# A change to a kernel

A Trainium2 kernel in raw Bass. Each change is traced through the code before it is run; then its result is given, and at the end why.

## The inputs

From the reference program:

~~~python
D_MODEL = 1024
BATCH = 1
SEQ = 512
DEPTH = 1
HEAD_DIM = 64
MIX_WIDTH = D_MODEL
A_WIDTH = D_MODEL // 4
A_HEADS = A_WIDTH // HEAD_DIM
A_DK = HEAD_DIM
A_DV = HEAD_DIM
B_WIDTH = D_MODEL // 2
B_BLOCKS = B_WIDTH // HEAD_DIM
B_CONV = 4
LRU_C = 8.0
C_WIDTH = MIX_WIDTH - A_WIDTH - B_WIDTH
C_HEADS = C_WIDTH // HEAD_DIM
C_DV = HEAD_DIM
C_DK = C_DV // 2
C_GATE_RANK = 16
C_GATE_NORM = 16.0
CHUNK = 64
D_FF = 2688
FFN_CONV = 3
EPS = 1e-6
F_FLOOR = 1e-20
IN_SIZES = (A_HEADS * A_DK, A_HEADS * A_DK, A_HEADS * A_DV, A_HEADS * A_DV,
            B_WIDTH, B_WIDTH,
            C_HEADS * C_DK, C_HEADS * C_DK, C_WIDTH, C_WIDTH, C_GATE_RANK)
IN_SPLITS = tuple(int(s) for s in np.cumsum(IN_SIZES)[:-1])
IN_COLS = int(sum(IN_SIZES))
DEPTH_2 = 2
Q_BLOCK = 128
N_MIXERS = 2
DIFF_HEADS = 8
DIFF_HEAD_DIM = D_MODEL // (2 * DIFF_HEADS)
SB_HEADS = 16
SB_HEAD_DIM = D_MODEL // SB_HEADS
N_GROUPS = 4
EXPERTS_PER_GROUP = 8
N_EXPERTS = N_GROUPS * EXPERTS_PER_GROUP
def setup_inputs(seed=0):
    out = dict(first_inputs(seed))
    for name, value in second_inputs(seed + 1).items():
        if name != "x":
            out[name + "_2"] = value
    return out
def setup_inputs(seed=0):
    import zlib
    import numpy as np
    out = dict(_drawn_inputs(seed))
    spreads = {}
    factors = {'rg_b_a': 4.77,
     'rg_b_x': 3.14,
     'gla_b_gate': 3.288,
     'gla_norm': 2.746,
     'norm1_g_2': 4.777,
     'norm2_g_2': 3.682,
     'diff_lambda_q2_2': 4.326,
     'diff_lambda_k2_2': 8.0,
     'diff_subln_g_2': 6.368,
     'router_group_b_2': 6.657,
     'router_expert_b_2': 7.187,
     'final_norm_g_2': 2.954}
    for name, (base, spread) in spreads.items():
        noise = np.random.default_rng([zlib.crc32(name.encode()), seed]).standard_normal(out[name].shape)
        drawn = base * np.exp(spread * noise) if base else spread * noise
        out[name] = jnp.asarray(drawn.astype(out[name].dtype))
    for name, factor in factors.items():
        out[name] = (out[name] * factor).astype(out[name].dtype)
    return out
~~~

## The kernel

This version passes the check below. Parts that the changes do not touch are left out, as marked.

~~~python
from contextlib import ExitStack, contextmanager
import concourse.bass as bass
from concourse import mybir
ALU = mybir.AluOpType
ACT = mybir.ActivationFunctionType
AX_X = mybir.AxisListType.X
F32 = mybir.dt.float32
I32 = mybir.dt.int32
U8 = mybir.dt.uint8
P = 128
T = 512
TT = T // P
D = 1024
KD = D // P
EPS = 1e-6
SUBLN_EPS = 1e-5
HEAD = 64
# ... lines 18 to 47 left out
class Chain:
# ... lines 49 to 54 left out
    def after(self, n):
        self.eng.wait_ge(self.sem, n)
# ... lines 57 to 68 left out
        self.slots, self.slot, self.before, self.held = list(range(RING)), [], [], {}
# ... lines 70 to 92 left out
        before = self.before[n]
# ... lines 94 to 97 left out
class Norm:
    def __init__(self, k, sems, counts, i, xn, apart):
        self.sems, self.counts, self.i, self.xn = sems, counts, i, xn
        self.banks = lambda tt: (k.ps[:, tt, :], k.ps[:, TT + tt, :]) if apart else (k.ps[:, 2 * tt, :], k.ps[:, 2 * tt + 1, :])
        self.ss, self.vr, self.rt, self.rstd = k.ss, k.vr, k.rt, k.rstd
    def after(self, eng, name, n):
        eng.wait_ge(self.sems[name], self.i * self.counts[name] + n)
NORM_COUNTS = {"sq": TT, "var": TT, "root": TT, "rstd_set": TT, "xn": TT, "turned": TT, "hT_act": TT, "hT_dve": TT}
ROW_NORM_COUNTS = {"sq": TT, "var": TT, "root": TT, "rstd_set": TT, "normed": TT}
def squares_scalar(act, k, s, tt, x_ready):
    x_ready(act, tt)
    col = slice(tt, tt + 1)
    act.activation(s.xn[:, tt, :], k.x[:, tt, :], ACT.Square, accum_out=s.ss[:, col]).then_inc(s.sems["sq"], 1)
    s.after(act, "var", tt + 1)
    act.activation(s.rt[:, col], s.vr[:, col], ACT.Sqrt).then_inc(s.sems["root"], 1)
def var_vector(dve, s, tt):
    col = slice(tt, tt + 1)
    s.after(dve, "sq", tt + 1)
    dve.tensor_scalar(s.vr[:, col], s.ss[:, col], 1.0 / D, EPS, ALU.mult, ALU.add).then_inc(s.sems["var"], 1)
def root_vector(dve, s, tt):
    col = slice(tt, tt + 1)
    s.after(dve, "root", tt + 1)
    dve.reciprocal(s.rstd[:, col], s.rt[:, col]).then_inc(s.sems["rstd_set"], 1)
    s.after(dve, "rstd_set", tt + 1)
# ... lines 122 to 124 left out
def scaled_vector(dve, k, s, tt):
    rstd_vector(dve, s, tt)
    dve.tensor_scalar(s.xn[:, tt, :], k.x[:, tt, :], s.rstd[:, tt:tt + 1], None, ALU.mult).then_inc(s.sems["xn"], 1)
def turn_tensor(pe, k, s, tt):
    s.after(pe, "xn", tt + 1)
    for c in range(KD):
        bank = s.banks(tt)[c // 4]
        mm = pe.transpose(bank[:, c % 4 * P:(c % 4 + 1) * P], s.xn[:, tt, c::KD], k.ident[:, :])
    mm.then_inc(s.sems["turned"], 1)
def turned_scalar(act, k, s, tt):
    s.after(act, "turned", tt + 1)
    for c in range(4, KD):
        ins = act.activation(k.hT[:, c, tt * P:(tt + 1) * P], s.banks(tt)[1][:, (c - 4) * P:(c - 3) * P], ACT.Identity,
                             bias=s.shift(c), scale=s.gain(c))
    ins.then_inc(s.sems["hT_act"], 1)
def turned_vector(dve, k, s, tt):
    s.after(dve, "turned", tt + 1)
    for c in range(4):
        ins = dve.tensor_scalar(k.hT[:, c, tt * P:(tt + 1) * P], s.banks(tt)[0][:, c * P:(c + 1) * P], s.gain(c), s.shift(c),
                                ALU.mult, ALU.add)
    ins.then_inc(s.sems["hT_dve"], 1)
def hT_ready(eng, s, tiles=TT):
    s.after(eng, "hT_act", tiles)
    s.after(eng, "hT_dve", tiles)
# ... lines 149 to 151 left out
def gained_vector(dve, k, s, tt, gain):
    dve.scalar_tensor_tensor(out=k.x[:, tt, :], in0=k.x[:, tt, :], scalar=s.rstd[:, tt:tt + 1], in1=gain,
                             op0=ALU.mult, op1=ALU.mult).then_inc(s.sems["normed"], 1)
def features(pe, out, w, cols, x, chunks=KD):
    for c in range(chunks):
        mm = pe.matmul(out, w[:, c, cols], x[:, c, :], start=(c == 0), stop=(c == chunks - 1))
    return mm
def tokens(pe, out, x, tt, w, chunks=KD):
    for c in range(chunks):
        mm = pe.matmul(out, x[:, c, tt * P:(tt + 1) * P], w[:, c, :], start=(c == 0), stop=(c == chunks - 1))
# ... lines 162 to 215 left out
def preps_for(unit):
    t, kind, i, _ = unit
# ... lines 218 to 238 left out
def first_block_tensor(pe, k):
# ... lines 240 to 348 left out
    for tt in range(TT):
# ... lines 350 to 363 left out
    def gate(j):
# ... lines 365 to 408 left out
    for tt in range(TT):
# ... lines 410 to 412 left out
        for tt in range(TT):
# ... lines 414 to 418 left out
    for tt in range(TT):
# ... lines 420 to 423 left out
def first_block_scalar(act, k):
# ... lines 425 to 469 left out
    def head_norm(ready, m):
# ... lines 471 to 473 left out
        act.activation(k.onorm[:, :, :].rearrange("p t c -> p (t c)"), k.ps[:, 2:4, :].rearrange("p b c -> p (b c)"), ACT.Square).then_inc(s.osq, 1)
        act.wait_ge(s.ovar, m + 1)
        act.activation(k.hrt[:, m, :], k.hvar[:, m, :], ACT.Sqrt).then_inc(s.oroot, 1)
# ... lines 477 to 479 left out
    act.activation(k.sp_e[:, :], k.sp_e[:, :], ACT.Exp, scale=-1.0).then_inc(s.par_act, 1)
# ... lines 481 to 498 left out
    def decay_gate():
# ... lines 500 to 502 left out
        act.activation(k.f2c, k.f2c, ACT.Exp, scale=-1.0).then_inc(s.par_act, 1)
        act.wait_ge(s.par_act, 6)
        act.activation(k.f2c, k.f2c, ACT.Ln, bias=k.one_col, scale=1.0).then_inc(s.ln_ready, 1)
    def decays(tiles):
        act.wait_ge(s.par_pool, 1)
        for t in tiles:
            act.activation(k.th(t), k.ga[:, t, :], ACT.Tanh, scale=k.sp8[:, t:t + 1]).then_inc(s.B_tanh, 1)
            act.wait_ge(s.B_tanh, t + 1)
            act.activation(k.ga[:, t, :], k.ga[:, t, :], ACT.Exp, scale=k.sp8n[:, t:t + 1]).then_inc(s.B_a, 1)
    def roots(tiles):
        for t in tiles:
            act.wait_ge(s.B_square, t + 1)
            act.activation(k.th(t), k.th(t), ACT.Sqrt).then_inc(s.B_sqrt, 1)
    empty(18)
    for n, (j, _) in enumerate(STEPS):
# ... lines 518 to 547 left out
def first_block_vector(dve, k, ch):
# ... lines 549 to 720 left out
    def head_sums(m):
        dve.wait_ge(s.osq, m + 1)
        sq = k.onorm[:, :, :].rearrange("p t (h d) -> p (t h) d", d=HEAD)
        ch.link(dve.tensor_reduce(k.hss[:, m, :], sq, AX_X, ALU.add))
        dve.tensor_scalar(k.hvar[:, m, :], k.hss[:, m, :], 1.0 / HEAD, EPS, ALU.mult, ALU.add).then_inc(s.ovar, 1)
    def head_scale(m, v, normed):
        dve.wait_ge(s.oroot, m + 1)
        sq = k.onorm[:, :, :].rearrange("p t (h d) -> p (t h) d", d=HEAD)
# ... lines 729 to 745 left out
    for tt in range(TT):
        dve.wait_ge(s.w_out_done, tt + 1)
        for half in range(2):
# ... lines 749 to 889 left out
def ffn_tensor(pe, k):
    s = k.s
    norm = k.norms[1]
# ... lines 893 to 936 left out
        half, r, sub = step // 4, step // 2 % 2, step % 2
# ... lines 938 to 973 left out
    for half in range(2):
# ... lines 975 to 977 left out
    for tt in range(TT):
# ... lines 979 to 1007 left out
    for half in range(2):
# ... lines 1009 to 1012 left out
def ffn_vector(dve, k, ch, a):
# ... lines 1014 to 1079 left out
    def spread(half):
        part = k.down_part.rearrange("p (u n) -> p u n", u=2)
        bank = lambda n: k.ps[:, (PRODUCTS.index(n) + 7 * half) % 8, :].rearrange("p (u n) -> p u n", u=2)
        x11, x12, x21, x22 = (x_part(half, rows, cols) for rows in range(2) for cols in range(2))
        add = lambda x, y: dve.tensor_tensor(x, x, y, ALU.add)
# ... lines 1085 to 1111 left out
    for tt in range(TT):
# ... lines 1113 to 1117 left out
        dve.wait_ge(k.row_norm.sems["normed"], tt + 1)
# ... lines 1119 to 1121 left out
        if tt:
            turned_vector(dve, k, k.norms[2], tt - 1)
    turned_vector(dve, k, k.norms[2], TT - 1)
# ... lines 1125 to 1140 left out
def qkv_blocks(w, second, first):
    low, high = slice(0, 4), slice(4, 8)
    return w[:, low, first], w[:, low, second], w[:, high, first], w[:, high, second]
def group_blocks(k, a, g):
    second, first = (slice(f % 4 * P, (f % 4 + 1) * P) for f in a.groups[g])
    return qkv_blocks(a.stream.view(feature_piece(a, a.groups[g][0])), second, first)
def value_blocks(k, a, v):
    return qkv_blocks(a.stream.view(a.first_piece + v), slice(256, 512), slice(0, 256))
# ... lines 1149 to 1155 left out
def single_feature(pe, k, a, f, bank):
    w = a.stream.view(feature_piece(a, f))
    return features(pe, k.ps[:, bank, :], w, slice(f % 4 * P, (f % 4 + 1) * P), k.hT)
def late_job(pe, k, a):
    single_feature(pe, k, a, 7, 7).then_inc(a.proj, 1)
def late_emptied_vector(dve, k, a):
    dve.wait_ge(a.proj, QKV_DONE[1])
    dve.tensor_scalar(k.q[:, 7, :], k.ps[:, 7, :], a.q_scale[7], None, ALU.mult).then_inc(a.evac, 1)
def activations(k):
    low, high = slice(0, 4), slice(4, 8)
# ... lines 1166 to 1173 left out
        mm = pe.matmul(value_bank(k, v, n)[:, tt * 256:(tt + 1) * 256], x[:, c, tt * P:(tt + 1) * P], w[:, c, :],
                       start=(tt == 0 and c == 0), stop=(c == 3), skip_group_check=True)
    return mm
def values_tensor(pe, k, a, tt, between=None):
    hT_ready(pe, a.norm, tt + 1)
# ... lines 1179 to 1187 left out
def values_late_tensor(pe, k, a, v, tiles, before=None, behind=None):
    mixed = {5: 1, 6: 2, 7: 3, 3: 4}
    summed = {5: 1, 6: 2, 4: 3, 7: 4}
    for n in VALUE_LATE:
# ... lines 1192 to 1201 left out
        for tt in tiles:
            if n in mixed:
                pe.wait_ge(a.mixed, a.mixed_at + 4 * tt + mixed[n])
            elif tt == 1:
                hT_ready(pe, a.norm)
            mm = value_product(pe, k, a, v, n, tt)
        if tiles[-1] == 1:
            mm.then_inc(a.proj if n == VALUE_LATE[-1] else a.prod, 1)
        if n == 4 and behind:
            behind()
def groups_tensor(pe, k, a):
    inputs = activations(k)
    for g in range(len(a.groups)):
        if g == a.single_before:
            pe.wait_ge(a.evac, a.evac_at + VALUE_EVACS + g - 1)
            single_feature(pe, k, a, 6, 6).then_inc(a.proj, 1)
# ... lines 1218 to 1222 left out
        for n in PRODUCTS:
# ... lines 1224 to 1231 left out
            if n == 7 and g == a.single_before:
                pe.wait_ge(a.proj_act, 4)
# ... lines 1234 to 1238 left out
            if n == PRODUCTS[-1]:
                mm.then_inc(a.proj, 1)
            elif n in (1, 6, 7):
                mm.then_inc(a.prod, 1)
def diff_qkv_tensor(pe, k, a):
    hT_ready(pe, a.norm, 2)
    values_tensor(pe, k, a, 0)
    turn_tensor(pe, k, a.norm, TT - 1)
    values_tensor(pe, k, a, 1)
    hT_ready(pe, a.norm, TT - 1)
# ... lines 1249 to 1252 left out
def sb_qkv_tensor(pe, k, a, t, cb):
    def third_placed():
        pe.wait_ge(cb.x_ready, TT - 1)
        placed_tensor(pe, k, t, cb, TT - 1, 4)
    turn_tensor(pe, k, a.norm, 0)
    placed_tensor(pe, k, t, cb, 2, 4)
    values_tensor(pe, k, a, 0, lambda: pe.wait_ge(cb.x_ready, 2))
    turn_tensor(pe, k, a.norm, 1)
    values_tensor(pe, k, a, 1, third_placed)
    turn_tensor(pe, k, a.norm, 2)
    hT_ready(pe, a.norm, TT - 1)
    values_late_tensor(pe, k, a, 0, (0,), lambda: pe.wait_ge(cb.x_ready, TT), lambda: turn_tensor(pe, k, a.norm, TT - 1))
# ... lines 1265 to 1271 left out
def groups_scalar(act, k, a):
    for g in range(len(a.groups)):
        if g == a.single_before:
            act.wait_ge(a.proj, group_done(a, g) - 1)
            act.mul(k.q[:, 6, :], k.ps[:, 6, :], a.q_scale[6]).then_inc(a.proj_act, 1)
# ... lines 1277 to 1280 left out
        if g and a.groups[g - 1][0] < 8:
            for f in a.groups[g - 1]:
                ins = act.mul(k.q[:, f, :], k.q[:, f, :], a.q_scale[f])
            ins.then_inc(a.proj_act, 1)
# ... lines 1285 to 1303 left out
def input_sum(dve, k, a, n, tt):
    low, high, own = slice(0, 4), slice(4, 8), slice(tt * P, (tt + 1) * P)
    first, last = own, slice((tt + 2) * P, (tt + 3) * P)
# ... lines 1307 to 1309 left out
    if n == 0:
        hT_ready(dve, a.norm, tt + 3)
# ... lines 1312 to 1321 left out
def value_parts(k, v):
    return [k.v[:, 2 * rows:2 * rows + 2, v * 512 + cols * 256:v * 512 + cols * 256 + 256] for rows in range(2) for cols in range(2)]
# ... lines 1324 to 1332 left out
def value_third_vector(dve, k, a, v, ch):
    _, x12, x21, x22 = value_parts(k, v)
# ... lines 1335 to 1340 left out
def value_last_vector(dve, k, a, v):
    x12 = value_parts(k, v)[1]
    dve.wait_ge(a.proj, v + 1)
# ... lines 1344 to 1358 left out
def group_sums_vector(dve, k, a, ch, g):
# ... lines 1360 to 1364 left out
    else:
        dve.wait_ge(a.proj, group_done(a, g - 2))
# ... lines 1367 to 1375 left out
def group_evacuated_vector(dve, k, a, ch, g):
# ... lines 1377 to 1391 left out
    dve.wait_ge(a.proj, group_done(a, g))
    dve.tensor_tensor(k.flat[:, a2:a2 + HALF_T], k.flat[:, a2:a2 + HALF_T], blocks[:, 7, :], ALU.subtract).then_inc(a.evac, 1)
    dve.wait_ge(a.evac, a.evac_at + VALUE_EVACS + g + 1)
def keep_clock(pe, k, bank, n):
    for _ in range(n):
        pe.matmul(k.ps[:, bank, 0:P], k.ident[:, :], k.ones[:, :], start=True, stop=True)
def out_proj_parts(pe, k, a, parts):
    for n in parts:
        c, tt, half = n // 4, n // 2 % 2, n % 2
# ... lines 1401 to 1403 left out
                a.stream.wait(pe, a.first_piece + 6 + piece)
        if n % 4 == 0:
            pe.wait_ge(a.oT_out, c + 1)
        mm = pe.matmul(k.ps[:, 2 * tt + half, :], k.oT[:, c, tt * P:(tt + 1) * P],
                       a.stream.view(a.first_piece + 6 + half)[:, c, :], start=(c == 0), stop=(c == KD - 1))
        if c == KD - 1 and half == 1:
            mm.then_inc(a.out, 1)
def out_proj_tensor(pe, k, a, m, begun=0):
    if not begun:
        for half in range(2):
            a.stream.wait(pe, a.first_piece + 6 + half)
    for tt in range(TT):
# ... lines 1416 to 1438 stand in the diff
        dve.wait_ge(a.gated, tt + 1)
# ... lines 1440 to 1455 stand in the diff
RSQRT_BITS = 1597463007.0
OUT_FRONT = {DIFF_UNITS + 2: range(0, 2), DIFF_UNITS + 3: range(2, 6), DIFF_UNITS + 4: range(6, 9), DIFF_UNITS + 8: range(9, 19)}
OUT_LAST = 19
NEWTON = 3
def diff_tensor(pe, k, a):
    def scores(i):
        h, qt = divmod(i, TT)
        if i >= 2:
            pe.wait_ge(a.biased, 2 * i - 2)
        for m in range(2):
            r = slice(m * HEAD, (m + 1) * HEAD)
            mm = pe.matmul(k.ps[:, 2 * (i % 2) + m, 0:(qt + 1) * P], k.q[r, h, qt * P:(qt + 1) * P],
                           k.k[r, h, 0:(qt + 1) * P], start=True, stop=True)
        mm.then_inc(a.scored, 1)
    def turn(i):
# ... lines 1471 to 1473 left out
        for kt in range(i % TT + 1):
            cols = slice(kt * P, (kt + 1) * P)
            mm = pe.transpose(k.ps[:, 4 + i % 2, cols], k.sm[i % TT][:, 0, cols], k.ident[:, :])
        mm.then_inc(a.turned, 1)
    def values(i):
        h, qt = divmod(i, TT)
        pe.wait_ge(a.turned_out, i + 1)
        if h >= 2 and qt == 0:
            pe.wait_ge(a.oT_out, h - 1)
# ... lines 1483 to 1485 left out
        mm.then_inc(a.valued, 1)
    def turn_head(h):
        pe.wait_ge(a.head_normed, h + 1)
        for tt in range(TT):
# ... lines 1490 to 1492 left out
    pe.wait_ge(a.proj_act, groups // 2)
# ... lines 1494 to 1509 left out
def diff_scalar(act, k, a):
    def exps(i):
        h, qt = divmod(i, TT)
        kw = (qt + 1) * P
        if h >= 3 and qt == 0:
            act.wait_ge(a.var, h - 2)
        for m in range(2):
            act.wait_ge(a.biased, 2 * i + m + 1)
            buf = k.sm[qt][:, m, 0:kw]
            total = k.first_sum[:, h % 3, qt:qt + 1] if m == 0 else k.second_sum[:, qt:qt + 1]
            act.activation(buf, buf, ACT.Exp, bias=k.nmax[:, i % 4, m:m + 1], scale=-1.0, accum_out=total).then_inc(a.exped, 1)
    def turned(i):
        kw = (i % TT + 1) * P
        act.wait_ge(a.turned, i + 1)
        if i >= 2:
            act.wait_ge(a.valued, i - 1)
        act.copy(k.aT[:, i % 2, 0:kw], k.ps[:, 4 + i % 2, 0:kw]).then_inc(a.turned_out, 1)
    def squares(h):
        act.wait_ge(a.valued, TT * h + TT)
        if h:
            act.wait_ge(a.var, h)
        act.activation(k.square, k.ps[:, 6 + h % 2, :], ACT.Square).then_inc(a.squared, 1)
    def head_out(h):
        act.wait_ge(a.head_turned, h + 1)
        act.activation(k.oT[:, h, :], k.ps[:, 6 + h % 2, :], ACT.Copy, scale=k.subln[:, 0:1]).then_inc(a.oT_out, 1)
# ... lines 1535 to 1543 left out
def diff_vector(dve, k, a, ch):
    def front(i):
        qt = i % TT
        kw = (qt + 1) * P
        dve.wait_ge(a.scored, i + 1)
# ... lines 1549 to 1554 left out
    def weigh(i):
        h, qt = divmod(i, TT)
        dve.wait_ge(a.exped, 2 * i + 2)
# ... lines 1558 to 1562 left out
    def variance(h):
        total, var, root = k.first_sum[:, h % 3, :], k.head_var, k.head_root
# ... lines 1565 to 1568 left out
        ch.link(dve.scalar_tensor_tensor(out=var, in0=total, scalar=SUBLN_EPS, in1=total, op0=ALU.mult, op1=ALU.mult))
        ch.link(dve.scalar_tensor_tensor(out=var, in0=k.head_ss, scalar=1.0 / P, in1=var, op0=ALU.mult, op1=ALU.add))
        if h:
            dve.wait_ge(a.head_normed, h)
        dve.tensor_scalar(root.bitcast(I32), var.bitcast(I32), -0.5, RSQRT_BITS, ALU.mult, ALU.add).then_inc(a.var, 1)
# ... lines 1574 to 1589 left out
def diff_gpsimd(pool, k, a):
    def newton(h):
        y, t, steps = k.head_root, k.head_step, 4 * NEWTON * h
        pool.wait_ge(a.var, h + 1)
# ... lines 1594 to 1604 left out
    for i in range(DIFF_STEPS):
        if i >= 9 and i % TT == 1:
            newton((i - 9) // TT)
        if i == DIFF_UNITS - 3:
            pool.wait_ge(a.scored, DIFF_UNITS)
# ... lines 1610 to 1618 left out
def sb_tile(kt, i, n=1):
    at = SB_AT[kt] + (i - kt) * P
    return slice(at, at + n * P)
def sb_tensor(pe, k, a):
    def scores(p):
        for c, (c0, _, tiles) in enumerate(SB_CHUNKS):
# ... lines 1625 to 1627 left out
            for kt in tiles:
                n = T - kt * P
                for h in range(2):
                    r = slice(h * HEAD, (h + 1) * HEAD)
                    out = k.ps[:, 2 * (i % 2) + h, SB_AT[kt] - c0:SB_AT[kt] - c0 + n]
                    mm = pe.matmul(out, k.k[r, p, kt * P:(kt + 1) * P], k.q[r, p, kt * P:T], start=True, stop=True)
            mm.then_inc(a.scored, 1)
    def sums(p):
        for h in range(2):
# ... lines 1637 to 1641 left out
            for c, (c0, n, _) in enumerate(SB_CHUNKS):
# ... lines 1643 to 1654 left out
    def values(p):
        if p:
            pe.wait_ge(a.oT_out, p)
        for h in range(2):
            pe.wait_ge(a.exped, 2 * p + h + 1)
# ... lines 1660 to 1664 left out
        mm.then_inc(a.valued, 1)
    groups = len(a.groups)
    pe.wait_ge(a.proj_act, groups // 2 + 1)
# ... lines 1668 to 1686 left out
def sb_scalar(act, k, a):
    def out(p):
        act.wait_ge(a.valued, p + 1)
        act.copy(k.oT[:, p, :], k.ps[:, 7, :]).then_inc(a.oT_out, 1)
    for p in range(SB_PAIRS + 1):
        if p >= 3:
            out(p - 3)
        if p < SB_PAIRS:
# ... lines 1695 to 1700 left out
            act.activation(log, log, ACT.Exp, scale=-1.0).then_inc(a.steps, 1)
            act.wait_ge(a.steps, 2 * p + 2)
            for h in range(2):
                act.activation(log[:, h, :], log[:, h, :], ACT.Ln, bias=k.one_col, scale=1.0).then_inc(a.logged, 1)
        if p >= 1:
            for h in range(2):
                z = k.z[:, (p - 1) % SB_AHEAD, h, :]
                act.wait_ge(a.added, 6 * (p - 1) + 3 * h + 3)
                act.activation(z, z, ACT.Exp).then_inc(a.exped, 1)
    for p in range(SB_PAIRS - 2, SB_PAIRS):
        out(p)
def sb_vector(dve, k, a):
    def mask(p):
        z = k.z[:, p % SB_AHEAD, :, :]
        if p >= SB_AHEAD:
            dve.wait_ge(a.valued, p - SB_AHEAD + 1)
        for c, (c0, n, tiles) in enumerate(SB_CHUNKS):
            i = 3 * p + c
            banks = k.ps[:, 2 * (i % 2):2 * (i % 2) + 2, :]
            dve.wait_ge(a.scored, i + 1)
# ... lines 1721 to 1735 left out
    def add(p):
        for h in range(2):
            for c, (c0, n, _) in enumerate(SB_CHUNKS):
# ... lines 1739 to 1754 left out
        sp, carry = k.log[h // 2 % 2][:, h % 2, :], k.carry[:, h % 4, :]
# ... lines 1756 to 1762 left out
def logits_tensor(pe, k, m, tt):
    hT_ready(pe, m.norm, tt + 1)
    if tt == 0:
        pe.wait_ge(m.router_landed, 64)
    for c in range(KD):
        mm = pe.matmul(k.ps[:, 2 * tt, 0:36], k.hT[:, c, tt * P:(tt + 1) * P], k.rw[:, c, :], start=(c == 0), stop=(c == KD - 1))
    mm.then_inc(m.logits, 1)
def router_tensor(pe, k, m):
# ... lines 1771 to 1774 left out
        mm = pe.matmul(rank[:, src + 1:TT + 1, :], k.ones[:, :], k.sel[:, src:src + 1, :].to_broadcast([P, TT - src, E]),
                       start=(src == 0), stop=(src == TT - 1), skip_group_check=True)
# ... lines 1777 to 1779 left out
    keep_clock(pe, k, 7, 28)
# ... lines 1781 to 1783 left out
        mm = pe.matmul(k.ps[:, 3, 0:2 * PAIRS], k.slot_hot[:, n, :], k.row_hot[:, n, :, :].rearrange("p v g -> p (v g)"),
                       start=(n == 0), stop=(n == 2 * TT - 1))
    mm.then_inc(m.tabled, 1)
    keep_clock(pe, k, 5, 12)
    pe.wait_ge(m.hot, 4)
    for n in range(2 * TT):
        mm = pe.matmul(k.ps[:, 7, 0:PAIRS], k.slot_hot[:, n, :], k.weight_hot[:, n, :], start=(n == 0), stop=(n == 2 * TT - 1))
    mm.then_inc(m.tabled, 1)
    keep_clock(pe, k, 5, 6)
def router_vector(dve, k, m, ch):
# ... lines 1794 to 1836 left out
    for tt in range(TT):
# ... lines 1838 to 1843 left out
    ch.after(n)
    for n, hot in enumerate(("hot1", "hot2")):
        done = ch.mark(dve.tensor_reduce(f("slot_f")[:, n * TT:(n + 1) * TT], f(hot), AX_X, ALU.add))
    ch.after(done)
# ... lines 1848 to 1857 left out
    for half in range(2):
        part = slice(half * TT, (half + 1) * TT)
# ... lines 1860 to 1899 left out
def moe_sync(sp, k, m, a, t):
# ... lines 1901 to 1904 left out
        n = SLOT_F // 2
        src = source[expert, :, :].rearrange("(p k) n -> p k n", k=chunks)[:, half * chunks // 2:(half + 1) * chunks // 2, :]
        sp.dma_start(dst[:, half * n:(half + 1) * n].rearrange("p (k n) -> p k n", k=chunks // 2), src).then_inc(landed, 16)
    def gate(pair, b, landed):
        weights(m.w_gate, moe_places(k, pair)[0][b], 2 * pair + b, landed)
    def up(pair, b, landed):
        weights(m.w_up, moe_places(k, pair)[1][b], 2 * pair + b, landed)
    def down(pair, b, landed):
        weights(m.w_down, moe_places(k, pair)[2][b], 2 * pair + b, landed)
    late = [a.stream.slot[a.first_piece + 6 + half] for half in range(2)]
    sp.wait_ge(a.proj, QKV_DONE[a.flip])
# ... lines 1916 to 1922 stand in the diff
            gate(0, slot, m.gate_landed)
        elif slot < 4:
# ... lines 1925 to 1931 stand in the diff
    sp.wait_ge(m.rows_stored, 16 * (TT - 1))
    sp.wait_ge(t.y_stored, 16)
    up(1, 0, m.up1_landed)
    places = moe_places(k, 1)
    for half in range(2):
        if half:
            sp.wait_ge(m.gated, 2)
        else:
            sp.wait_ge(m.half_gated, 1)
        half_weights(m.w_up, places[1][1], 3, KD, half, m.up1_landed)
        half_weights(m.w_down, places[2][0], 2, KH, half, m.down1_landed)
    sp.wait_ge(m.upped, 2)
    down(1, 1, m.down1_landed)
    gate(2, 0, m.gate_landed)
    sp.wait_ge(m.downed, 2)
    gate(2, 1, m.gate_landed)
    up(2, 0, m.up_landed)
    sp.wait_ge(m.gated, 3)
# ... lines 1950 to 1953 left out
    gate(3, 0, m.gate1_landed)
    sp.wait_ge(m.downed, 3)
    gate(3, 1, m.gate1_landed)
    up(3, 0, m.up1_landed)
    sp.wait_ge(m.gated, 4)
# ... lines 1959 to 1962 left out
    def later(i, gate_landed, up_landed, down_landed):
        experts = [sp.value_load(k.meta[0:1, bass.ds(i * 2 + 1 + b, 1)], min_val=0, max_val=E - 1) for b in range(2)]
        gates, ups, downs = moe_places(k, 0)
        sp.wait_ge(m.gated, i + 1)
        for b in range(2):
            weights(m.w_gate, gates[b], experts[b], gate_landed)
# ... lines 1969 to 1975 left out
    with sp.Fori(0, last - 4) as i:
        later(i + 4, m.gate_landed, m.up_landed, m.down_landed)
    later(last, m.gate1_landed, m.up1_landed, t.down_landed)
    sp.wait_ge(t.y_stored, last * 16 + 16)
    for tt in range(TT):
        src = t.y_rows.rearrange("(c t p) d -> p t c d", c=2, t=TT)[:, tt, :, :]
        sp.dma_start(k.yg[:, 2 * tt:2 * tt + 2, :], src).then_inc(t.loaded[tt], 16)
def moe_tensor(pe, k, m, t):
    halves = (slice(0, BLOCK), slice(BLOCK, P))
    def hidden(i, pair, gate_landed, up_landed, first=False):
# ... lines 1986 to 1993 left out
        for kind, (landed, done) in enumerate(((gate_landed, m.gated), (up_landed, m.upped))):
            pe.wait_ge(*landed)
            for c in range(KD):
                for b, slots in enumerate(halves):
# ... lines 1998 to 2002 left out
            mm.then_inc(done, 1)
# ... lines 2004 to 2011 left out
        for half in range(2):
            mm = down_half(pe, k, moe_places(k, pair)[2], half)
        mm.then_inc(m.downed, 1)
    for opened in (m.x_turned, m.gated, m.upped, m.downed, m.h_turned):
        pe.sem_inc(opened, 1)
    for pair in range(4):
        gate_landed, up_landed, down_landed = ((m.gate_landed, m.up_landed, m.down_landed),
# ... lines 2019 to 2021 left out
        hidden(pair, pair, (gate_landed, count), (up_landed, count + more), first=(pair == 0))
        results(pair, (down_landed, count + more))
    last = last_pair(pe, k, m)
    with pe.Fori(0, last - 4) as i:
        hidden(i + 4, 0, (m.gate_landed, i * 32 + 96), (m.up_landed, i * 32 + 96))
        results(0, (m.down_landed, i * 32 + 96))
    hidden(last, 0, (m.gate1_landed, 96), (m.up1_landed, 112))
def down_half(pe, k, downs, half):
    for c in range(KH):
        for b, slots in enumerate((slice(0, BLOCK), slice(BLOCK, P))):
# ... lines 2032 to 2035 left out
def moe_scalar(act, k, m):
    def pair(i):
        act.wait_ge(m.x_turned, i + 2)
        act.wait_ge(m.upped, i + 1)
        for c in range(KD // 2):
            ins = act.activation(k.xT[:, c, :], k.ps[:, 0, c * P:(c + 1) * P], ACT.Identity,
                                 bias=m.norm.shift(c), scale=m.norm.gain(c))
        ins.then_inc(m.xT_act, 1)
        act.wait_ge(m.gated, i + 2)
# ... lines 2045 to 2054 left out
def moe_vector(dve, k, m, a, t, ch):
    def hidden(i):
        dve.wait_ge(m.x_turned, i + 2)
        dve.wait_ge(m.upped, i + 1)
        for c in range(KD // 2, KD):
            ins = dve.tensor_scalar(k.xT[:, c, :], k.ps[:, 1, (c - 4) * P:(c - 3) * P], m.norm.gain(c), m.norm.shift(c),
# ... lines 2061 to 2072 left out
    for i in range(2):
        hidden(i)
        if i == 0:
            dve.wait_ge(a.gate_ready, 2)
# ... lines 2077 to 2083 left out
def last_slots_vector(dve, k, m, ch, last, whole):
    ch.mark(dve.tensor_copy(k.last_weight, k.slot_weight[:, bass.ds(last, 1)]))
    for tt in range(TT):
        done = ch.mark(dve.tensor_scalar(k.last_token[:, tt:tt + 1], k.slot_token[:, bass.ds(last, 1)], -float(tt * P), None, ALU.add))
    dve.wait_ge(m.hidden, last + 2)
    ch.after(done)
    for tt in range(TT):
        done = ch.mark(dve.tensor_scalar(k.last_hot[:, tt, :], k.count_up, k.last_token[:, tt:tt + 1], k.last_weight,
                                         ALU.is_equal, ALU.mult))
    for n, tt in enumerate(whole):
        for c in range(2):
            weight = k.weights[:, c * TT + tt:c * TT + tt + 1]
            done = ch.mark(dve.tensor_scalar(k.last_diag[:, 2 * n + c, :], k.ident[:, :], weight, None, ALU.mult))
    ch.after(done)
def last_results_tensor(pe, k, t, cb):
    pe.wait_ge(t.down_landed, 32)
    for half in range(2):
        down_half(pe, k, moe_places(k, 0)[2], half).then_inc(cb.halves, 1)
    pe.wait_ge(cb.ys_set, 2)
def placed_tensor(pe, k, t, cb, tt, bank):
# ... lines 2104 to 2106 left out
    for half in range(2):
        cols = slice(half * 512, (half + 1) * 512)
        out = k.ps[:, bank + half, :]
        mm = pe.matmul(out, k.last_hot[:, tt, :], k.ys[:, cols], start=True, stop=not whole)
        for c in range(2 * whole):
            mm = pe.matmul(out, k.last_diag[:, 2 * t.whole.index(tt) + c, :], k.yg[:, 2 * tt + c, cols], start=False, stop=(c == 1))
    mm.then_inc(cb.placed, 1)
def combine_vector(dve, k, t, cb, tt, choices=(0, 1)):
# ... lines 2115 to 2119 left out
def last_results_vector(dve, k, cb, half):
    dve.wait_ge(cb.halves, half + 1)
    cols = slice(half * 512, (half + 1) * 512)
    dve.tensor_tensor(k.ys[:, cols], k.ps[:, 5 + half, :], k.gate_m[:, cols], ALU.mult).then_inc(cb.ys_set, 1)
def placed_vector(dve, k, cb, tt, bank):
    dve.wait_ge(cb.placed, tt + 1)
    halves = k.x[:, tt, :].rearrange("p (h n) -> p h n", h=2)
    dve.tensor_tensor(halves, k.ps[:, bank:bank + 2, :], halves, ALU.add).then_inc(cb.x_ready, 1)
    dve.wait_ge(cb.x_ready, tt + 1)
# ... lines 2129 to 2139 left out
def moe_gpsimd(pool, k, m, t):
    for tt in range(TT):
        m.norm.after(pool, "xn", tt + 1)
        pool.dma_start(k.x_rows[tt * P:(tt + 1) * P, :], k.xn[:, tt, :])\
            .then_inc(m.rows_stored if tt + 1 < TT else t.y_stored, 16)
    pool.memset(k.xg, 0.0).then_inc(m.xg_clear, 1)
def moe_rows_gpsimd(pool, k, w, m, a, t, l):
# ... lines 2147 to 2158 left out
    if l == 1:
        gain = w["final_norm_g"].rearrange("(a d) -> a d", a=1).to_broadcast([P, D])
        pool.dma_start(k.gain_2, gain).then_inc(a.gain_landed, 16)
    pool.wait_ge(a.gate_landed, 32 * 2)
    pool.tensor_tensor(k.gate_m, k.gate_m, k.gate_m_b, ALU.add).then_inc(a.gate_ready, 1)
# ... lines 2164 to 2178 left out
PARAM_AT = {name: sum(n for _, n in PARAM_ROWS[:i]) for i, (name, _) in enumerate(PARAM_ROWS)}
PARAMS = sum(n for _, n in PARAM_ROWS)
ROUTE = [("logits", 36), ("g_max", 1), ("g_exp", 4), ("g_hot", 4), ("g_tmp", 4), ("top_order", 1), ("e_mask", 32),
         ("e_tmp", 32), ("v1", 1), ("v2", 1), ("hot1", 32), ("hot2", 32), ("past", 32), ("e2", 1), ("g_sum", 1)]
def make_constants(pool, k, ch):
# ... lines 2184 to 2193 left out
    for i, half in enumerate(LEVELS):
# ... lines 2195 to 2210 left out
def parameters_vector(dve, k):
    s = k.s
    dve.wait_ge(s.rows_turned, 1)
    dve.tensor_copy(k.cols[:, :], k.ps[:, 7, 0:PARAMS]).then_inc(s.cols_ready, 1)
# ... lines 2215 to 2240 left out
def modulation_gpsimd(pool, k):
# ... lines 2242 to 2250 left out
    for l in range(2):
        for i, v in enumerate((0, 1, 3, 4)):
            pool.dma_start(k.mod[:, l, i, :], k.mod_rows[l, v, :].rearrange("(p k) -> p k", p=P)).then_inc(s.mod_landed, 16)
            pool.dma_start(k.modb[:, l, i, :], k.ada_b[l, v * D:(v + 1) * D].rearrange("(p k) -> p k", p=P)).then_inc(s.mod_landed, 16)
# ... lines 2255 to 2277 left out
def gate_row_loads(pool, k, a, l, v, out, tmp):
    pool.dma_start(out, k.mod_rows[l, v:v + 1, :].to_broadcast([P, D])).then_inc(a.gate_landed, 16)
    pool.dma_start(tmp, k.ada_b[l:l + 1, v * D:(v + 1) * D].to_broadcast([P, D])).then_inc(a.gate_landed, 16)
def gate_rows(pool, k, a, l, v, out, tmp):
    gate_row_loads(pool, k, a, l, v, out, tmp)
    gate_row_sum(pool, a, out, tmp)
def gate_row_sum(pool, a, out, tmp):
    pool.wait_ge(a.gate_landed, 32)
    pool.tensor_tensor(out, out, tmp, ALU.add).then_inc(a.gate_ready, 1)
# ... lines 2287 to 2290 left out
def place(k, nc, ctx):
# ... lines 2292 to 2294 left out
    xbuf = sb("x", [P, TT * D])
# ... lines 2296 to 2298 left out
    arena = sb("arena", [P, ARENA])
    k.ps = ctx.enter_context(nc.psum_tensor("ps", [P, 8, 512], F32))
# ... lines 2301 to 2310 left out
    k.ident, k.ones, k.before = sb("ident", [P, P]), sb("ones", [P, P]), sb("before", [P, P])
    k.masks = sb("masks", [P, N_LEVELS, P], U8)
    k.cols = sb("cols", [P, PARAMS])
    k.col = lambda name, i: k.cols[:, PARAM_AT[name] + i:PARAM_AT[name] + i + 1]
    k.cols_of = lambda name: k.cols[:, PARAM_AT[name]:PARAM_AT[name] + dict(PARAM_ROWS)[name]]
# ... lines 2316 to 2321 left out
    k.ss, k.vr, k.rt, k.rstd = (sb(n, [P, TT]) for n in ("ss", "vr", "rt", "rstd"))
    k.meta = sb("meta", [1, 2 + MAX_BLOCKS], I32)
    k.xn_first, k.xn, k.xn_late = at(10764, TT, D), at(0, TT, D), at(10752, TT, D)
# ... lines 2325 to 2338 left out
    k.S = at(14860, 2, T)
# ... lines 2340 to 2351 left out
    k.gain_1, k.zero, k.first_product, k.down_part = at(14852, D), at(15876, 512), at(17080, HALF_T), at(11780, T)
# ... lines 2353 to 2360 left out
    k.q, k.k, k.v = at(0, KD, T), at(4096, KD, T), at(8192, TT, D)
# ... lines 2362 to 2367 left out
    k.gate_diff, k.gate_diff_b, k.tmp_diff = at(4096, D), at(4096 + D, D), at(12800, D)
# ... lines 2369 to 2373 left out
    k.gate_sb, k.gate_sb_b, k.tmp_sb = at(12288, D), at(13568, D), at(14848, D)
# ... lines 2375 to 2390 left out
    k.xg, k.xT, k.sg, k.hid, k.hTt, k.ys = (at(8192, D), at(9216, KD, P), at(10240, HID), at(10752, HID), at(11264, KH, P),
                                            at(11776, D))
# ... lines 2393 to 2407 left out
    k.gate_m, k.gate_m_b = at(off, D), at(off + D, D)
    off += 2 * D
    assert off + D <= 17336, off
    k.gain_2 = at(off, D)
    k.yg = at(0, 2 * TT, D)
def semaphores(nc, prefix, names):
    return [nc.alloc_semaphore(name=prefix + n) for n in names.split()]
@contextmanager
def part(nc):
    before = nc.snapshot_sems()
# ... lines 2418 to 2421 left out
def norm_group(nc, k, where, homes, rows):
    norm, row = ({name: nc.alloc_semaphore(name=where + prefix + name) for name in counts} if n else {}
                 for prefix, counts, n in (("norm_", NORM_COUNTS, len(homes)), ("row_norm_", ROW_NORM_COUNTS, rows)))
    return ([Norm(k, norm, NORM_COUNTS, i, xn, apart) for i, (xn, apart) in enumerate(homes)],
            [Norm(k, row, ROW_NORM_COUNTS, i, k.xn_late if where == "first_" else k.xn, False) for i in range(rows)])
# ... lines 2427 to 2429 left out
def plan_first_block(k, w):
# ... lines 2431 to 2455 left out
    for half in (1, 0):
# ... lines 2457 to 2459 left out
    gate, value = (rows_strided(w[name][0]) for name in ("ffn_w_gate", "ffn_w_val"))
    c0 = PAIRED * P
    st.add([piece(st, gate, c0, P, 0, 2 * P), piece(st, value, c0, P, P, 2 * P)], s, "ffn_plain", 2)
    for group in range(0, GROUPS_FFN, 2):
        src = (gate, value)[group // 2 % 2]
# ... lines 2465 to 2467 left out
    for i, (half, r) in enumerate(DOWN_ORDER):
# ... lines 2469 to 2472 left out
def plan_attention(st, a, w_in, w_out, out_slots):
    for n, used in QKV_PIECES[a]:
        st.add([piece(st, rows_strided(w_in), n * 512, 512)], a, "proj", used)
    st.rotate(*out_slots)
    for half in range(2):
        st.add([piece(st, rows_tiled(w_out), half * 512, 512)], a, "out", TT)
def first_semaphores(nc, k):
    s = k.s = Kit()
    (s.constants, s.VA_gated, s.pool_chain, s.dve_chain,
# ... lines 2482 to 2488 left out
     s.dist_steps) = semaphores(
# ... lines 2490 to 2496 left out
        ffn_conv ffn_gelu ffn_mult down_done x2_ready
        rows_clear mod_landed mod_steps gain_landed dist_steps""")
    s.row_out, s.cond_clear = (nc.alloc_semaphore(name=n) for n in ("row_out", "cond_clear"))
    s.x_landed = [nc.alloc_semaphore(name=f"x_landed{tt}") for tt in range(TT)]
    k.used["first"] = {"main_done": s.main_done, "w_out_done": s.w_out_done, "ffn_plain": s.ffn_plain,
                       "ffn_done": s.ffn_done, "down_done": s.down_done}
    s.osq, s.ovar, s.oroot = semaphores(nc, "", "osq ovar oroot")
    return s
def layer_semaphores(nc, k, w, l, norm1, norm2):
    a, m = Kit(), Kit()
    a.q_scale = [-HEAD ** -0.5 / slope if l == 0 else HEAD ** -0.5 for slope in SLOPES]
    a.lends, a.flip, a.groups, a.single_before = l == 1, l, QKV_GROUPS[l], (len(QKV_GROUPS[0]), 6)[l]
# ... lines 2509 to 2516 stand in the diff
    else:
        (a.steps, a.logged, a.softplus, a.summed, a.later_ready, a.gain_landed, a.masked, a.added, a.carried) = semaphores(
            nc, "sb_", """steps logged softplus summed later_ready gain_landed masked added carried""")
    a.scores_read = (a.masked, 3 * SB_PAIRS) if l else (a.biased, 2 * DIFF_UNITS)
    if l == 0:
        s = k.s
        a.prod, a.first_out, a.evac, a.sums, a.mixed = s.ffn_prod, s.ffn_first_out, s.ffn_evac, s.ffn_sums, s.ffn_mixed
        a.prod_at, a.first_at, a.evac_at = 3 * GROUPS_FFN + 12, GROUPS_FFN + 2, FFN_EVACS
        a.sums_at, a.mixed_at = GROUPS_FFN + DOWN_STEPS, 12
    else:
        a.prod, a.first_out, a.evac, a.sums, a.mixed = semaphores(nc, "sb_", "prod first_out evac sums mixed")
        a.prod_at = a.first_at = a.evac_at = a.sums_at = a.mixed_at = 0
    k.used[("diff", "sb")[l]] = {"proj": a.proj, "out": a.out, "evac": a.evac}
    (m.router_landed, m.logits, m.diffs, m.exps, m.chosen, m.ranked, m.routed, m.rows_stored, m.x_landed,
     m.x_turned, m.xT_act, m.xT_dve, m.gate_landed, m.up_landed, m.down_landed, m.gated, m.upped, m.downed, m.hidden,
     m.silu, m.h_turned, m.hT_out, m.y_dve, m.xg_clear, m.y_indexed, m.table_ready, m.hot, m.tabled, m.indexed,
     m.gate1_landed, m.up1_landed, m.down1_landed, m.half_gated) = semaphores(
        nc, f"moe{l}_", """router_landed logits diffs exps chosen ranked routed rows_stored x_landed x_turned xT_act
        xT_dve gate_landed up_landed down_landed gated upped downed hidden silu h_turned hT_out y_dve
# ... lines 2536 to 2538 left out
    a.norm, m.norm = norm1, norm2
    for v, n in enumerate((norm1, norm2)):
# ... lines 2541 to 2547 left out
def combine_semaphores(nc, l):
    cb = Kit()
    cb.halves, cb.ys_set, cb.placed, cb.combined, cb.x_ready = semaphores(
        nc, f"combine{l}_", "halves ys_set placed combined x_ready")
# ... lines 2552 to 2576 left out
def small_loads(sp, k, w):
    s = k.s
    for i, name in enumerate(("q1", "k1", "q2", "k2")):
# ... lines 2580 to 2584 left out
    for l in range(2):
        for i, name in enumerate(("norm1_g", "norm2_g")):
            sp.dma_start(k.gains[:, 2 + 2 * l + i, :], w[name][l].rearrange("(p k) -> p k", p=P)).then_inc(s.gains_landed, 16)
def first_part(nc, k, w):
    s = first_semaphores(nc, k)
    k.norms, (k.row_norm,) = norm_group(nc, k, "first_", ((k.xn_first, True), (k.xn, True), (k.xn_late, False), (k.xn, False)), 1)
    for i, n in enumerate(k.norms[:2]):
# ... lines 2592 to 2599 left out
    def x2_normed(eng, tt):
        eng.wait_ge(k.row_norm.sems["normed"], tt + 1)
    with nc.Block() as block:
        @block.sync
        def _(sp):
# ... lines 2605 to 2620 left out
        def _(pool):
# ... lines 2622 to 2627 left out
            pool.dma_start(k.gain_1, w["norm_final"].rearrange("(a d) -> a d", a=1).to_broadcast([P, D])).then_inc(s.gain_landed, 16)
# ... lines 2629 to 2634 left out
            k.norms[2].after(pool, "turned", TT)
# ... lines 2636 to 2638 left out
        def _(act):
            act.preload_act_table(ACT.Sqrt)
# ... lines 2641 to 2645 left out
            for tt in range(TT):
# ... lines 2647 to 2649 left out
                if tt:
                    turned_scalar(act, k, k.norms[0], tt - 1)
            turned_scalar(act, k, k.norms[0], TT - 1)
            first_block_scalar(act, k)
            act.wait_ge(s.gains_landed, 16 * 6)
            for tt in range(TT):
                squares_scalar(act, k, k.norms[1], tt, x1)
                if tt:
                    turned_scalar(act, k, k.norms[1], tt - 1)
            turned_scalar(act, k, k.norms[1], TT - 1)
            ffn_scalar(act, k)
            act.wait_ge(s.mod_steps, 9)
            for tt in range(TT):
                squares_scalar(act, k, k.row_norm, tt, x2)
                squares_scalar(act, k, k.norms[2], tt, x2_normed)
                if tt:
                    turned_scalar(act, k, k.norms[2], tt - 1)
            turned_scalar(act, k, k.norms[2], TT - 1)
# ... lines 2668 to 2675 left out
        def _(pe):
# ... lines 2677 to 2680 left out
            out_proj_tensor(pe, k, a, m, begun=2)
# ... lines 2682 to 2684 left out
        def _(dve):
            ch = Chain(dve, s.dve_chain)
            for tt in range(TT):
# ... lines 2688 to 2690 left out
                if tt:
                    turned_vector(dve, k, k.norms[0], tt - 1)
# ... lines 2693 to 2696 left out
            turned_vector(dve, k, k.norms[0], TT - 1)
# ... lines 2698 to 2714 left out
def second_part(nc, k, w, out):
    first, last = (combine_semaphores(nc, l) for l in range(2))
    tail_semaphores(k.tails[1], 1, lambda name: nc.alloc_semaphore(name=name))
    chain, stored = semaphores(nc, "second_", "dve_chain stored")
    (norm1, norm2), (final,) = norm_group(nc, k, "second_", ((k.xn, False), (k.xn, False)), 1)
    norm1.banks = lambda tt: (k.ps[:, 6, :], k.ps[:, 7, :])
    a, m = layer_semaphores(nc, k, w, 1, norm1, norm2)
    def x_ready(eng, tt):
        eng.wait_ge(first.x_ready, tt + 1)
    def x_last(eng, tt):
        eng.wait_ge(last.x_ready, tt + 1)
    with nc.Block() as block:
        @block.sync
        def _(sp):
# ... lines 2729 to 2732 left out
            for tt in range(TT):
                final.after(sp, "normed", tt + 1)
# ... lines 2735 to 2737 left out
        def _(pool):
            attention_gpsimd(pool, k, w, a, m, 1)
        @block.scalar
        def _(act):
            act.preload_act_table(ACT.Sqrt)
            for tt in range(TT):
                squares_scalar(act, k, norm1, tt, x_ready)
                if tt == 2:
                    qkv_scalar(act, k, a)
                turned_scalar(act, k, norm1, tt)
# ... lines 2748 to 2753 left out
            act.preload_act_table(ACT.Sqrt)
# ... lines 2755 to 2757 left out
        def _(pe):
# ... lines 2759 to 2765 left out
            out_proj_tensor(pe, k, a, m, begun=2)
# ... lines 2767 to 2772 left out
        def _(dve):
# ... lines 2774 to 2780 left out
            for tt in range(TT):
# ... lines 2782 to 2792 left out
                turned_vector(dve, k, norm1, tt)
# ... lines 2794 to 2816 left out
            for tt in range(TT):
# ... lines 2818 to 2820 left out
                root_vector(dve, final, tt)
                gained_vector(dve, k, final, tt, k.gain_2)
def two_block_kernel(nc, w, out):
    with ExitStack() as ctx:
# ... lines 2825 to 2829 left out
        k.x_rows = nc.dram_tensor("token_rows", [T, D], F32).ap()
        k.tails = [Kit(), Kit()]
        for l, t in enumerate(k.tails):
            t.y_rows = nc.dram_tensor(f"output_rows{l}", [2 * T, D], F32).ap()
# ... lines 2834 to 2885 left out
~~~

## The check

Each version is built for the chip and then run in the instruction-level simulator with its race detector on. The run must end, and the outputs must be finite and agree with the reference within bounds. A version can fail by a data race, a semaphore race, a deadlock, NaN or inf, wrong values, a read of memory that it has not written, or a refusal by the build. The simulator fills memory that was never written with NaN and refuses most reads of bytes that still belong to an earlier tile. The race detector takes semaphore waits and drains, with what follows from them, as order. Queue order serves between TensorE's matmuls and transposes, except in the row-tile case below; on another engine it does not order a compute instruction's write after an earlier compute instruction's read, whatever the distance. It also counts as data races, when nothing orders them, two engines on one PSUM bank and 32-partition quadrant, reads included; two matmuls from different row tiles of one tiling mode into one bank and quadrant; and two Pool instructions in which different Q7 cores both read or both write the same 16 partitions, the cores being counted from each operand's start partition. A wait on an engine's compute instruction covers its earlier compute instructions. Most reads of SBUF or PSUM bytes last written under another tensor's name are refused, padding included.

## Change 1, to the kernel above

~~~diff
--- before.py
+++ after.py
@@ -1416,23 +1416,22 @@
         if tt >= begun:
             for half in range(2):
                 mm = tokens(pe, k.ps[:, 2 * tt + half, :], k.oT, tt, a.stream.view(a.first_piece + 6 + half))
-            mm.then_inc(a.out, 1)
+                if half or tt == TT - 1:
+                    mm.then_inc(a.out, 1)
         if tt > begun // 2:
             turn_tensor(pe, k, m.norm, tt - 1 - begun // 2)
         if tt - begun // 2 >= 2:
             logits_tensor(pe, k, m, tt - 2 - begun // 2)
-    if begun:
-        turn_tensor(pe, k, m.norm, TT - 2)
-        logits_tensor(pe, k, m, TT - 3)
-    hT_ready(pe, m.norm, TT - 2)
-    keep_clock(pe, k, 3, 10)
+    turn_tensor(pe, k, m.norm, TT - 2)
+    keep_clock(pe, k, 1, 10)
     turn_tensor(pe, k, m.norm, TT - 1)
+    logits_tensor(pe, k, m, TT - 3)
     logits_tensor(pe, k, m, TT - 2)
     logits_tensor(pe, k, m, TT - 1)
     keep_clock(pe, k, 7, 16)
 def out_proj_vector(dve, k, a, m, gate, tmp):
     dve.wait_ge(a.gate_ready, 1)
-    for tt in range(TT):
+    for tt in range(TT - 1):
         dve.wait_ge(a.out, tt + 1)
         halves = [t.rearrange("p (h n) -> p h n", h=2) for t in (tmp, gate)]
         dve.tensor_tensor(halves[0], k.ps[:, 2 * tt:2 * tt + 2, :], halves[1], ALU.mult).then_inc(a.gated, 1)
@@ -1440,16 +1439,46 @@
         dve.tensor_tensor(k.x[:, tt, :], k.x[:, tt, :], tmp, ALU.add).then_inc(a.x_ready, 1)
         dve.wait_ge(a.x_ready, tt + 1)
         scaled_vector(dve, k, m.norm, tt)
-        if tt:
-            turned_vector(dve, k, m.norm, tt - 1)
+        if tt == 1:
+            turned_vector(dve, k, m.norm, 0)
+    last_out_vector(dve, k, a, m, gate, tmp)
+    turned_vector(dve, k, m.norm, TT - 3)
+    scaled_last_vector(dve, k, m.norm)
+    turned_vector(dve, k, m.norm, TT - 2)
     turned_vector(dve, k, m.norm, TT - 1)
+def last_out_vector(dve, k, a, m, gate, tmp):
+    tt, s = TT - 1, m.norm
+    for half in range(2):
+        cols = slice(half * 512, (half + 1) * 512)
+        dve.wait_ge(a.out, TT + half)
+        dve.tensor_tensor(tmp[:, cols], k.ps[:, 2 * tt + half, :], gate[:, cols], ALU.mult).then_inc(a.gated, 1)
+        dve.wait_ge(a.gated, TT + half)
+        dve.tensor_tensor(k.x[:, tt, cols], k.x[:, tt, cols], tmp[:, cols], ALU.add).then_inc(a.x_ready, 1)
+        if not half:
+            dve.wait_ge(a.left_squared, 1)
+            dve.tensor_scalar(s.vr[:, tt:TT], s.rstd[:, tt:TT], 1.0 / D, EPS, ALU.mult, ALU.add).then_inc(s.sems["var"], 1)
+    dve.wait_ge(a.x_ready, TT + 1)
+def scaled_last_vector(dve, k, s):
+    tt = TT - 1
+    root_vector(dve, s, tt)
+    dve.tensor_scalar(s.xn[:, tt, :], k.x[:, tt, :], s.rstd[:, tt:TT], None, ALU.mult).then_inc(s.sems["xn"], 1)
 def out_proj_scalar(act, k, a, m):
     def x_ready(eng, tt):
         eng.wait_ge(a.x_ready, tt + 1)
-    for tt in range(TT):
+    for tt in range(TT - 1):
         squares_scalar(act, k, m.norm, tt, x_ready)
-        if tt:
-            turned_scalar(act, k, m.norm, tt - 1)
+        if tt == 1:
+            turned_scalar(act, k, m.norm, 0)
+    tt, n = TT - 1, m.norm
+    for half, (total, done) in enumerate(((n.rstd, a.left_squared), (n.ss, n.sems["sq"]))):
+        cols = slice(half * 512, (half + 1) * 512)
+        act.wait_ge(a.x_ready, TT + half)
+        act.activation(n.xn[:, tt, cols], k.x[:, tt, cols], ACT.Square, accum_out=total[:, tt:TT]).then_inc(done, 1)
+    n.after(act, "var", TT)
+    n.after(act, "sq", TT)
+    act.activation(n.rt[:, tt:TT], n.ss[:, tt:TT], ACT.Sqrt, bias=n.vr[:, tt:TT], scale=1.0 / D).then_inc(n.sems["root"], 1)
+    turned_scalar(act, k, m.norm, TT - 3)
+    turned_scalar(act, k, m.norm, TT - 2)
     turned_scalar(act, k, m.norm, TT - 1)
 DIFF_UNITS = DIFF_HEADS * TT
 DIFF_STEPS = DIFF_UNITS + 9
@@ -1916,7 +1945,7 @@
     lent = range(SB_LENT, RING) if a.lends else ()
     for slot in sorted(range(RING), key=lambda n: (n in late, n in lent)):
         if slot in late:
-            sp.wait_ge(a.out, TT)
+            sp.wait_ge(a.out, TT + 1)
         elif slot in lent:
             sp.wait_ge(a.valued, SB_PAIRS)
         if slot < 2:
@@ -1925,7 +1954,7 @@
             up(0, slot - 2, m.up_landed)
         else:
             down(0, slot - 4, m.down_landed)
-    sp.wait_ge(a.x_ready, TT)
+    sp.wait_ge(a.x_ready, TT + 1)
     gate(1, 0, m.gate1_landed)
     sp.wait_ge(m.logits, TT)
     gate(1, 1, m.gate1_landed)
@@ -2509,8 +2538,9 @@
     a.piece_at = {n: i for i, (n, _) in enumerate(QKV_PIECES[("diff", "sb")[l]])}
     a.stream, a.first_piece = (k.stream1, k.stream2)[l], (k.diff_piece, 0)[l]
     (a.proj, a.proj_act, a.out, a.gated, a.x_ready, a.gate_landed, a.gate_ready, a.scored, a.valued,
-     a.exped, a.oT_out) = semaphores(
-        nc, f"attention{l}_", """proj proj_act out gated x_ready gate_landed gate_ready scored valued exped oT_out""")
+     a.exped, a.oT_out, a.left_squared) = semaphores(
+        nc, f"attention{l}_", """proj proj_act out gated x_ready gate_landed gate_ready scored valued exped oT_out
+        left_squared""")
     if l == 0:
         (a.biased, a.weighed, a.turned, a.turned_out, a.squared, a.var, a.newton, a.rooted, a.head_normed, a.head_turned) = semaphores(
             nc, "diff_", """biased weighed turned turned_out squared var newton rooted head_normed head_turned""")
~~~

### Trace

1. The hunks, in order.
 - `out_proj_tensor`: for the last tile `a.out` rises once per half. The tail becomes turn(2), `keep_clock` on bank 1 (was bank 3, after `hT_ready(pe, m.norm, TT - 2)`), turn(3), logits(1), (2), (3), `keep_clock` on bank 7.
 - `out_proj_vector`: its loop covers tiles 0 to 2, with turned(0) after tile 1. Then come `last_out_vector`, turned(1), `scaled_last_vector`, turned(2) and turned(3). Touched: `tmp`, `k.x`, `vr`, `rstd`, `xn`, banks 6 and 7, `a.gated`, `a.x_ready`.
 - `out_proj_scalar`: its loop covers tiles 0 to 2. Tile 3 is squared in halves, into `rstd[:, 3:4]` and `ss[:, 3:4]`, then one Sqrt with bias `vr`, then the turned calls.
 - `moe_sync`: two waits go from TT to TT + 1.
 - `layer_semaphores`: `left_squared` is added.

2. `a.out`, by hand with TT = 4. Both visible callers pass `begun=2`. `out_proj_parts` increments on `c == KD - 1 and half == 1` for tt 0 and 1, giving 1 and 2. The loop gives 3 at tt=2 (half 1 only), 4 at tt=3 half 0, 5 at half 1. The Vector waits are 1, 2, 3, then `TT + half` = 4 and 5. Each value means the banks about to be read are complete: 6 at 4, 7 at 5. While Vector reads bank 6, TensorE may write bank 7, which is a different bank. The Trainium skill's PSUM page makes the collision unit bank × quadrant, so this overlap is clean.

3. Does another waiter still believe that `a.out` = 4 means all finished? `if slot in late: sp.wait_ge(a.out, TT + 1)` is updated. `st.add([piece(st, rows_tiled(w_out), half * 512, 512)], a, "out", TT)` keeps TT. That count would matter if a later piece of the same stream took the second half's slot, since that half is still read at value 4. The two out pieces are the last added by `plan_attention`. Layer 1 uses `k.stream2` from piece 0, and the expert weights take these slots through the explicit TT + 1 wait. No printed line adds a piece to either stream behind them. The body of the stream class is left out, so this closes on the printed lines only.

4. Vector, tile 3. Before `tmp[:, 0:512]` is written, the old reader of `tmp` (the tile 2 add) is covered by `dve.wait_ge(a.x_ready, tt + 1)` at 3. The product raises `gated` to 4 and the wait is `TT + 0` = 4. The add raises `x_ready` to 4. In half 1, `gated` and its wait are both 5, `x_ready` becomes 5, and `dve.wait_ge(a.x_ready, TT + 1)` follows. The halves use disjoint columns of `tmp`, `gate` and `k.x`.

5. Scalar, tile 3. Half 0 waits `x_ready` 4, reads `k.x[:, 3, 0:512]` and writes `xn[:, 3, 0:512]` and `rstd[:, 3:4]`. Vector's concurrent add touches columns 512 to 1024 only. Earlier readers of `rstd[:, 3]` are Vector instructions of a previous norm, older than the instruction waited on, so the wait covers them. Half 1 waits 5 and uses `ss[:, 3:4]`, whose earlier Vector reader is covered likewise.

6. Could the early write to `xn[:, 3, 0:512]` hit something that the second half of the projection still reads, since value 4 no longer means TensorE is finished? That half reads `k.oT` and a weight slot. `k.xn` is `at(0, TT, D)`, words 0 to 4096, the home of `q`. The passing code already wrote tiles 0 to 2 of it (words 0 to 3072) while later projection tiles read `oT`. The left-out placement of `oT` would have to touch words 3072 to 3584 and no lower ones. A contiguous block of 4096 words starting there would cover most of `k.k` at 4096, which `scores` reads while `oT` fills, and would also cover `gate_diff` at 4096. That is implausible, so only a small doubt remains.

7. The statistic. Vector waits `left_squared` 1, reads `rstd[:, 3]` and writes `vr[:, 3]` = left/D + EPS, raising `var` to 4. The earlier reader of `vr[:, 3]`, a Scalar Sqrt, is older than the Square behind `left_squared`. Scalar waits `var` 4 and `sq` 4, then forms sqrt(ss/D + vr) = sqrt((left + right)/D + EPS), the same value as before apart from rounding. The ScalarE page gives func(scale·in + bias) with a per-partition pointer bias, so the operand is legal. `n.after(act, "sq", TT)` covers the same-engine read of the accumulator.

8. Vector then overwrites `rstd[:, 3]` with the reciprocal, after its own earlier read of that column. Queue order does not order that pair. `root_vector` waits `root` 4; Scalar raised it after waiting `var` 4, which that Vector read itself raised. The chain orders the pair. `rstd_set` is waited before use. The write of `xn[:, 3, :]` over both Squares is ordered by `root` 4, the Scalar instruction after them.

9. Norm counts: `sq`, `var`, `root`, `rstd_set` and `xn` each give 3 + 1 = 4, and `turned`, `hT_act` and `hT_dve` give 4. The offsets `self.i * self.counts[name]` of other norms still hold.

10. TensorE tail and PSUM. In the loop, tt=2 runs the banks 4 and 5 projection and turn(0); tt=3 runs banks 6 and 7, turn(1) and logits(0). Then turn(2) waits `xn` 3. Does clocking bank 1 collide with Scalar's read of tile 0's upper half there? logits(0) ran first, with `hT_ready(pe, m.norm, tt + 1)` = 1 on both engines, so bank 1 is already emptied. turn(3) waits `xn` 4, behind Vector's reads of banks 6 and 7. logits(1), (2), (3) write banks 2, 4, 6, each after `hT_ready` for that tile. Bank 7 is clocked after `hT_ready` 4.

11. Could the new order lock up? turn(1) needs `xn` 2, which Vector issues before turned(0). turned(0) needs turn(0), run before the tt=3 projection. logits(0) needs turned(0) on both engines, each reached after tile 1. turn(2) needs `xn` 3, Vector's tile 2. Vector's `left_squared` wait needs Scalar at `x_ready` 4, already raised. Scalar's `var` 4 is raised before Vector's half 1. Vector's turned(1) needs `turned` 2, given by turn(1). turn(3) needs `xn` 4, which needs `root` 4, which Scalar issues before any of its remaining turned calls. Scalar and Vector then take tiles 1, 2, 3 with `turned` already 2 and 3, then 4. logits(1) sits after turn(3) and depends on nothing behind itself. No cycle.

12. The other waiters. `sp.wait_ge(a.x_ready, TT + 1)` now follows both adds, so the expert weights behind it cannot overwrite a live `tmp`. On the Pool queue, `moe_gpsimd` waits `xn` 4 for row 3 before its `memset` of `k.xg`, and that covers every add. Parts of `moe_rows_gpsimd` are left out; a remaining TT wait there would be harmless if it runs behind the `xn` 4 wait.

13. Build. `left_squared` is one semaphore more per layer, against the 256 on the core, of which some are reserved. The total cannot be formed, as most of the first block's names are left out; snapshots per part suggest reuse between parts. All other buffers exist already, and slicing `tmp` and `gate` by columns yields ordinary two-dimensional operands.

14. Nothing found leads to a failure. The riskiest new access is the reuse of `rstd[:, 3:4]` as the left half's total and then as the reciprocal; it closes by `s.after(dve, "root", tt + 1)` through Scalar's `n.after(act, "var", TT)`. Remaining doubts are the unseen placement of `oT`, the unchanged stream count and the semaphore budget. The forecast is a pass.

Verdict before the run: it passes the check (chance of passing: 85 in 100).

### Result

The version passed the check. It also gave the right result on a Trainium2 chip.

## Why change 1 passed

A near version failed with a data race:

~~~text
RaceCondition: Single-core race (core 0)
READ(arena) without proper synchronization with prior op WRITE(arena) that updates moe0_gate1_landed to 16, but this READ only waited on moe0_gate1_landed >= 0. The prior op is SDMA packets on HWDGE queue of SP (qSPDynamicHW) engines 0,1,2,3,4,5,6,7,8,9,10,11,12,13,14,15 (#91 on engine 0).
Prior Instruction I-206 :  SP DMACopy wait:S[attention0_x_ready]>=4 out=[dt.float32@arena_set+4096:[[18124, 128], [1, 4096]]] in=[dt.float32@in_expert_w_gate_set+1048576:[[4096, 128], [1, 4096]]] queue=qSPDynamicHW mode=Copy oob_is_err=True cce_op=AluOpType.bypass single_packet=False ant_dge_precooked=True  update:S[moe0_gate1_landed]+=16
[cut]
~~~

From that version to this one:

~~~diff
--- before.py
+++ after.py
@@ -1423,10 +1423,8 @@
         if tt - begun // 2 >= 2:
             logits_tensor(pe, k, m, tt - 2 - begun // 2)
-    if begun:
-        turn_tensor(pe, k, m.norm, TT - 2)
-        logits_tensor(pe, k, m, TT - 3)
-    hT_ready(pe, m.norm, TT - 2)
-    keep_clock(pe, k, 3, 10)
+    turn_tensor(pe, k, m.norm, TT - 2)
+    keep_clock(pe, k, 1, 10)
     turn_tensor(pe, k, m.norm, TT - 1)
+    logits_tensor(pe, k, m, TT - 3)
     logits_tensor(pe, k, m, TT - 2)
     logits_tensor(pe, k, m, TT - 1)
@@ -1442,7 +1440,8 @@
         dve.wait_ge(a.x_ready, tt + 1)
         scaled_vector(dve, k, m.norm, tt)
-        if tt:
-            turned_vector(dve, k, m.norm, tt - 1)
+        if tt == 1:
+            turned_vector(dve, k, m.norm, 0)
     last_out_vector(dve, k, a, m, gate, tmp)
+    turned_vector(dve, k, m.norm, TT - 3)
     scaled_last_vector(dve, k, m.norm)
     turned_vector(dve, k, m.norm, TT - 2)
@@ -1469,6 +1468,6 @@
     for tt in range(TT - 1):
         squares_scalar(act, k, m.norm, tt, x_ready)
-        if tt:
-            turned_scalar(act, k, m.norm, tt - 1)
+        if tt == 1:
+            turned_scalar(act, k, m.norm, 0)
     tt, n = TT - 1, m.norm
     for half, (total, done) in enumerate(((n.rstd, a.left_squared), (n.ss, n.sems["sq"]))):
@@ -1479,4 +1478,5 @@
     n.after(act, "sq", TT)
     act.activation(n.rt[:, tt:TT], n.ss[:, tt:TT], ACT.Sqrt, bias=n.vr[:, tt:TT], scale=1.0 / D).then_inc(n.sems["root"], 1)
+    turned_scalar(act, k, m.norm, TT - 3)
     turned_scalar(act, k, m.norm, TT - 2)
     turned_scalar(act, k, m.norm, TT - 1)
@@ -1955,5 +1955,5 @@
         else:
             down(0, slot - 4, m.down_landed)
-    sp.wait_ge(a.x_ready, TT)
+    sp.wait_ge(a.x_ready, TT + 1)
     gate(1, 0, m.gate1_landed)
     sp.wait_ge(m.logits, TT)
~~~

The easiest place to break is the count behind `sp.wait_ge(a.x_ready, TT + 1)`. `last_out_vector` raises `a.x_ready` once per half, so the value is 4 after the left add and 5 only after the right one. The SP queue loads `gate(1, 0, m.gate1_landed)` behind that wait, into arena words 4096 to 8191 by the message, where `k.gate_diff` stands (`at(4096, D)`).

The near version kept `sp.wait_ge(a.x_ready, TT)`. Its message shows this load, I-206, as `wait:S[attention0_x_ready]>=4`, writing 4096 words per partition of `arena`, and a later READ of `arena` with no wait on `moe0_gate1_landed`. The cut message does not name the reader. Likely it is the right half's product on Vector, reading `gate[:, cols]`: `k.gate_diff` lies in the loaded words, `k.tmp_diff` at 12800 does not, and that product runs between counts 4 and 5. The original kernel's `TT` was enough because the fourth increment came from the whole-tile add.

The deciding rule comes from the code and the message: a wait that guards an overwrite must name a count reached after the last reader. The other differing hunks reorder the turned and logits calls, drop one `hT_ready` and clock bank 1 in place of bank 3; on the printed lines they do not touch this load, and they still balance, with `hT_ready(pe, m.norm, tt + 1)` guarding each bank that the logits write.

The trace in hindsight. Step 12 decided it: "`sp.wait_ge(a.x_ready, TT + 1)` now follows both adds", which is exactly the line the near version lacked. Recounted: `x_ready` reaches 3 in the loop, then 4 and 5; `a.out` reaches 1, 2, 3, 4, 5; `gated` ends at 5; `var`, `sq`, `root` and `xn` end at 4. Step 12 speaks of a live `tmp` where the load in the message covers `gate_diff`. Step 14 named the `rstd` reuse as riskiest, while the near run shows the SP wait was the sharper edge. Step 6 rested on the unseen `oT` placement and a guess, step 3 on the unseen stream class, step 13 on an unseen semaphore total; the pass settles all three for the check, and the chip run gave right results too.

To carry over. When one increment is split into two, list every wait on that semaphore on every queue, including DMA loads that reuse the buffers, and check that each wait that guards an overwrite names a count reached after the last reader.
